# A change to a kernel

A Trainium2 kernel in Tile. Each change is traced through the code before it is run; then its result is given, and at the end why.

## The inputs

From the reference program:

~~~python
D_MODEL = 1024
BATCH = 1
SEQ = 256
DEPTH = 2
N_META = 16
HG_HEADS = 8
HG_DK = 128
HG_DV = D_MODEL // HG_HEADS
HG_DIM_K = HG_HEADS * HG_DK
HG_DIM_V = HG_HEADS * HG_DV
CHUNK = 16
PAD_FRONT = (-N_META) % CHUNK
CONV_DIM = D_MODEL
CONV_WIDTH = 31
D_FF = 2816
N_EXPERTS = 8
TOP_K = 2
D_FF_EXPERT = 3584
N_DENSE = (DEPTH + 1) // 2
N_MOE = DEPTH // 2
DN_ALPHA = (2 * DEPTH) ** 0.25
DN_BETA = (8 * DEPTH) ** -0.25
LN_EPS = 1e-5
RMS_EPS = 1e-6
OFF_Q = 0
OFF_F = OFF_Q + HG_DIM_K
OFF_I = OFF_F + HG_DIM_K
OFF_OG = OFF_I + HG_DIM_V
OFF_CV = OFF_OG + HG_DIM_V
OFF_CG = OFF_CV + CONV_DIM
OFF_GA = OFF_CG + CONV_DIM
OFF_GB = OFF_GA + D_MODEL
IN_COLS = OFF_GB + D_MODEL
kernel_name = "hgrn2_conformer_gated_moe_deepnorm"
~~~

The reference program's inputs, by name, type and shape:

~~~text
x: float32 [1, 256, 1024]
meta_tokens: float32 [16, 1024]
ln_in_g: float32 [1024]
ln_in_b: float32 [1024]
w_in: float32 [2, 1024, 8192]
lower_bounds: float32 [2, 1024]
hg_norm_g: float32 [2, 1024]
w_hg_out: float32 [2, 1024, 1024]
conv_w: float32 [2, 31, 1024]
conv_b: float32 [2, 1024]
conv_ln_g: float32 [2, 1024]
conv_ln_b: float32 [2, 1024]
w_conv_out: float32 [2, 1024, 1024]
w_out: float32 [2, 1024, 1024]
ln1_g: float32 [2, 1024]
ln1_b: float32 [2, 1024]
ffn_w_gate: float32 [1, 1024, 2816]
ffn_w_up: float32 [1, 1024, 2816]
ffn_w_down: float32 [1, 2816, 1024]
moe_router: float32 [1, 1024, 8]
moe_w_gate: float32 [1, 8, 1024, 3584]
moe_w_up: float32 [1, 8, 1024, 3584]
moe_w_down: float32 [1, 8, 3584, 1024]
ln2_g: float32 [2, 1024]
ln2_b: float32 [2, 1024]
~~~

## The kernel

This version passes the check below. Parts that the changes do not touch are left out, as marked.

~~~python
from contextlib import ExitStack
import concourse.bass as bass
import concourse.tile as tile
from concourse import mybir
from concourse.masks import make_identity
F32 = mybir.dt.float32
F32R = mybir.dt.float32r
I32 = mybir.dt.int32
U8 = mybir.dt.uint8
AF = mybir.ActivationFunctionType
ALU = mybir.AluOpType
AX = mybir.AxisListType
PSUM = bass.MemoryType.PSUM
P = 128
D = 1024
KB = D // P
NM = 16
S = 256
T = NM + S
# ... lines 20 to 23 left out
NE = 8
FFE = 3584
# ... lines 26 to 29 left out
CW = 256
CAP = 128
VECS = ["ln_in_g", "ln_in_b", "lower_bounds", "hg_norm_g", "conv_b", "conv_ln_g", "conv_ln_b",
        "ln1_g", "ln1_b", "ln2_g", "ln2_b"]
def f32(ap):
    return ap.bitcast(F32)
# ... lines 36 to 58 left out
    def activation(self, out, in_, func, **k):
        need = self.SETS.get(func)
        if need and need != self.now:
            self.eng.preload_act_table_set(need)
            self.now = need
        return self.eng.activation(out, in_, func, **k)
class Trunk:
    def __init__(self, ctx, tc, I, out, dbg=None):
        self.ctx, self.tc, self.nc, self.I, self.out = ctx, tc, tc.nc, I, out
        self.dbg = dbg or {}
        pool = lambda name, bufs, **k: ctx.enter_context(tc.tile_pool(name=name, bufs=bufs, **k))
# ... lines 70 to 72 left out
        self.hs = pool("halves", 17)
        self.tp = pool("temps", 6)
        self.sp = pool("small", 2)
        self.dp = tc.tile_pool(name="mixer", bufs=1)
        self.mp = None
        self.ps = pool("psum", 3, space=PSUM)
# ... lines 79 to 81 left out
        self.stream, self.fill, self.pend = [], [], []
        self.t_pe = self.t_dve = 0.0
        self.V = Priced(self.nc.vector, self)
        self.A = Tables(self.nc.scalar)
    def name(self, s="t"):
        self.n += 1
        return f"{s}{self.n}"
    def half(self, n, dt=F32, nm="hs", k=4):
        return self.hs.tile([P, k, n], dt, tag="hs", name=self.name(nm))
    def wide(self, n):
        return self.hs.tile([P, 4, n], F32, tag="wide", name=self.name("wide"), bufs=2)
    def halves(self, n, dt=F32, nm="hs"):
        return Halves([self.half(n, dt, nm), self.half(n, dt, nm)])
    def tmp(self, shape, dt=F32):
        return self.tp.tile(shape, dt, tag="tmp", name=self.name("tmp"))
    def mm(self, shape=(P, 512)):
        return self.ps.tile(list(shape), F32, tag="mm", name=self.name("mm"))
    def ca(self, shape=(P, 512)):
        return self.pc.tile(list(shape), F32, tag="ca", name=self.name("ca"))
    def st(self, shape=(P, 512)):
        return self.pst.tile(list(shape), F32, tag="st", name=self.name("st"))
    def pump(self):
        if self.stream:
            try:
                next(self.stream[0])
            except StopIteration:
                self.stream.pop(0)
        self.t_dve = max(self.t_dve, self.t_pe - 6.0)
        while self.fill and self.t_dve < self.t_pe:
            try:
                next(self.fill[0])
            except StopIteration:
                self.fill.pop(0)
    def drain(self, fill=True):
        while self.stream:
            try:
                next(self.stream[0])
            except StopIteration:
                self.stream.pop(0)
        while fill and self.fill:
            try:
                next(self.fill[0])
            except StopIteration:
                self.fill.pop(0)
    def flush(self):
        pend, self.pend = self.pend, []
        for f in pend:
            f()
# ... lines 130 to 132 left out
    def dumph(self, name, hv, n, lo=None):
        if name in self.dbg:
            for i in range(2):
# ... lines 136 to 138 left out
                if lo is not None:
                    self.nc.vector.tensor_tensor(t, a, f32(lo.t[i]), op=ALU.add)
# ... lines 141 to 143 left out
    def split(self, hi, lo, src, eng=None):
        self.A.activation(hi, src, AF.Copy)
        (eng or self.V).tensor_tensor(lo, src, f32(hi), op=ALU.subtract)
    def plan(self):
        I = self.I
# ... lines 149 to 151 left out
        def layer(l):
            wi = I["w_in"][l]
            mat = {n: (wi, i * D) for i, n in enumerate(["Q", "F", "I", "OG", "CV", "CG", "GA", "GB"])}
            mat["CO"], mat["HO"], mat["WO"] = [(I[n][l], 0) for n in ("w_conv_out", "w_hg_out", "w_out")]
            for n, j in self.order:
                w, c = mat[n]
                u.append(cols(w, c + j * CW))
# ... lines 159 to 163 left out
        for j in range(FF // CW):
            u.append(cols(I["ffn_w_gate"][0], j * CW))
            u.append(cols(I["ffn_w_up"][0], j * CW))
        wd = I["ffn_w_down"][0]
        for c in range(4):
            for a, b in ((0, 8), (8, 16), (16, 22)):
                u.append(wd[a * P:b * P, c * CW:(c + 1) * CW].rearrange("(k p) n -> p k n", p=P))
# ... lines 171 to 175 left out
    def load_ahead(self, upto):
        while len(self.loaded) < min(upto, len(self.units)):
            src = self.units[len(self.loaded)]
            t = self.rawp.tile([P, 2048], F32, tag="raw", name=self.name("raw"))
            k, n = src.shape[1], src.shape[2]
            v = t[:, :k * n].rearrange("p (k n) -> p k n", k=k)
            self.nc.sync.dma_start(v, src)
            self.loaded.append((t, k, n))
    def prep(self, upto):
        while len(self.ready) < min(upto, len(self.units)):
# ... lines 186 to 193 left out
            self.ready.append([a[:, :m].rearrange("p (k n) -> p k n", k=k) for a in (hi, lo)])
# ... lines 195 to 202 left out
    def gemm(self, x, lo, n, evac, psums=None, start=True, stop=True, kmap=None, kouter=False):
# ... lines 204 to 207 left out
        ps = psums or [self.mm((P, n)) for _ in range(2)]
        its = [(i, c) for i in range(k) for c in range(2)] if kouter else [(i, c) for c in range(2) for i in range(k)]
        for j, (i, c) in enumerate(its):
            xh, xl = x[0].blk(kmap[i], lo, lo + n), x[1].blk(kmap[i], lo, lo + n)
            a = slice(c * P, (c + 1) * P)
            first, last = start and i == 0, stop and i == k - 1
            nc.tensor.matmul(ps[c], whi[:, i, a], xh, start=first, stop=False)
            nc.tensor.matmul(ps[c], whi[:, i, a], xl, start=False, stop=False)
            nc.tensor.matmul(ps[c], wlo[:, i, a], xh, start=False, stop=last)
            self.t_pe += 3 * n * 0.000427
            if j == k - 1:
                self.flush()
# ... lines 220 to 222 left out
        if evac:
            self.pend.append(lambda: evac(ps))
        return ps
    def consts(self):
        nc, cp, I = self.nc, self.cp, self.I
        self.ident = cp.tile([P, P], F32, name="ident")
        make_identity(nc, self.ident)
        self.ones = cp.tile([P, P], F32, name="ones")
        nc.vector.memset(self.ones, 1.0 / D)
# ... lines 232 to 236 left out
    def level_masks(self):
        nc, cp = self.nc, self.cp
        self.masks = {}
        for h in (0, 1, 2, 4, 8, 16, 32, 64):
            f = self.tmp([P, P])
            if h == 0:
                nc.vector.tensor_copy(f, self.ident)
# ... lines 244 to 255 left out
    def params(self):
        nc, cp, I = self.nc, self.cp, self.I
        rows = self.tmp([P, P])
# ... lines 259 to 273 left out
        pt = self.st()
        nc.tensor.transpose(pt[:, :P], rows, self.ident)
        self.cols = cp.tile([P, P], F32, name="cols")
        nc.vector.tensor_copy(self.cols, pt[:, :P])
        self.cw = []
        for l in range(2):
            a = I["conv_w"][l].rearrange("j (b p) -> (j b) p", p=P)
            t0, t1 = self.tmp([P, P]), self.tmp([P, P])
            nc.scalar.dma_start(t0, a[0:P])
            nc.scalar.dma_start(t1[:120], a[P:248])
            pt = self.st()
            nc.tensor.transpose(pt[:, 0:P], t0, self.ident)
            nc.tensor.transpose(pt[:, P:248], t1[:120], self.ident[:120, :120])
            c = cp.tile([P, TAPS, KB], F32, name=f"cw{l}")
            nc.vector.tensor_copy(c.rearrange("p j b -> p (j b)"), pt[:, :248])
            self.cw.append(c)
    def col(self, nm, b, l=0):
        i = self.colix[nm] + l * KB + b
        return self.cols[:, i:i + 1]
    def lower_bound(self):
# ... lines 294 to 303 left out
        v.tensor_tensor(s, e0, e1, op=ALU.add)
        v.reciprocal(s, s)
        v.tensor_tensor(p0, e0, s, op=ALU.mult)
        v.tensor_tensor(e1, e1, s, op=ALU.mult)
        v.tensor_tensor(lb, p0, e1, op=ALU.add)
# ... lines 309 to 311 left out
        v.tensor_tensor(z, lb, has, op=ALU.mult)
        v.tensor_scalar(m, has, -1.0, 1.0, op0=ALU.mult, op1=ALU.add)
        v.tensor_tensor(z, z, m, op=ALU.add)
        self.A.activation(z, z, AF.Ln)
        v.tensor_scalar(m, m, -1e30, None, op0=ALU.mult)
        v.tensor_tensor(c[:, 0, :], z, m, op=ALU.add)
        v.tensor_scalar(c[:, 1, :], lb, -1.0, 1.0, op0=ALU.mult, op1=ALU.add)
# ... lines 319 to 325 left out
    def tok_stats(self, t, k):
        nc = self.nc
        st = self.sp.tile([P, 2, 6], F32, tag="bst", name=self.name("bst"))
        for c in range(2):
            nc.vector.bn_stats(st[:k, c, :], t[:k, c * 512:(c + 1) * 512])
        mv = self.sp.tile([P, 2], F32, tag="bmv", name=self.name("bmv"))
        nc.vector.bn_aggr(mv[:k], st[:k].rearrange("p c s -> p (c s)"))
        return mv, self.rstd_col(mv, k)
    def load_tokens(self):
        nc, I = self.nc, self.I
        x, m = I["x"][0], I["meta_tokens"]
        self.xt = []
        for i, (a, k) in enumerate(((0, 128), (128, 128), (256, 16))):
            t = self.hs.tile([P, D], F32, tag="hs", name=self.name("xt"))
# ... lines 340 to 344 left out
            self.xt.append((t, a, k))
    def input_norm(self):
        nc = self.nc
        for t, a, k in self.xt:
            mv, r = self.tok_stats(t, k)
            nc.vector.tensor_scalar(t[:k], t[:k], mv[:k, 0:1], r[:k], op0=ALU.subtract, op1=ALU.mult)
        hi, lo = self.halves(T, F32R, "h_hi"), self.halves(T, F32R, "h_lo")
        for b in range(KB):
            pt = self.mm((P, T))
            for t, a, k in self.xt:
                nc.tensor.transpose(pt[:, a:a + k], t[:k, b * P:(b + 1) * P], self.ident[:k, :k])
            f = self.tmp([P, T])
            nc.vector.tensor_scalar(f, pt, self.col("ln_in_g", b), self.col("ln_in_b", b),
                                    op0=ALU.mult, op1=ALU.add)
            self.split(hi.blk(b), lo.blk(b), f)
        return hi, lo
    def norm_sums(self, s, r, first, eng=None):
        nc = self.nc
        s1, s2 = s
        if first:
            self.A.activation(s1, r, AF.Copy)
            self.A.activation(s2, r, AF.Square)
        else:
            q = self.tmp(list(r.shape))
            self.A.activation(q, r, AF.Square)
            eng = eng or self.V
            eng.tensor_tensor(s1, s1, r, op=ALU.add)
            eng.tensor_tensor(s2, s2, q, op=ALU.add)
    def new_sums(self, n):
        t = self.tp.tile([P, 2, n], F32, tag="sums", name=self.name("sums"), bufs=1)
        return t[:, 0, :], t[:, 1, :]
    def norm_stats(self, s, n):
        nc = self.nc
        mu, e2 = self.st((P, n)), self.st((P, n))
        nc.tensor.matmul(mu, self.ones, s[0], start=True, stop=True)
        nc.tensor.matmul(e2, self.ones, s[1], start=True, stop=True)
        v = self.tmp([P, n])
# ... lines 382 to 384 left out
        rs = self.tp.tile([P, n], F32, tag="rstd", name=self.name("rstd"), bufs=1)
        self.A.activation(v, v, AF.Ln, bias=self.eps[:, 0:1])
        self.A.activation(rs, v, AF.Exp, scale=-0.5)
        return mu, rs
    def normed(self, r, mu, rs):
        t = self.tmp(list(r.shape))
        self.V.tensor_tensor(t, r, mu, op=ALU.subtract)
        self.V.tensor_tensor(t, t, rs, op=ALU.mult)
        return t
    def post_norm(self, r, s, g, b):
# ... lines 395 to 397 left out
        for i in range(KB):
            t = self.normed(r.blk(i), mu, rs)
            f = self.tmp([P, T])
# ... lines 401 to 403 left out
    def residual(self, r, h, ps, i, s):
        t = self.tmp([P, T])
        self.V.scalar_tensor_tensor(t, f32(h[1].blk(i)), ALPHA, ps, op0=ALU.mult, op1=ALU.add)
        self.V.scalar_tensor_tensor(r.blk(i), f32(h[0].blk(i)), ALPHA, t, op0=ALU.mult, op1=ALU.add)
        self.norm_sums(s, r.blk(i), i == 0)
    def conv(self, l, u, ready, s, t0, n, out):
        nc = self.nc
        cw = self.cw[l]
        for j in range(4):
# ... lines 413 to 415 left out
            acc = [self.st((P, n)) for _ in range(2)]
            for tap in range(TAPS):
                for c in range(2):
                    b = 2 * j + c
                    src = u.blk(b, t0 + tap, t0 + tap + n)
                    w = cw[:, tap, b:b + 1]
                    if tap == 0:
                        self.V.tensor_scalar(acc[c], src, w, self.col("conv_b", b, l), op0=ALU.mult, op1=ALU.add)
                    else:
                        self.V.scalar_tensor_tensor(acc[c], src, w, acc[c], op0=ALU.mult, op1=ALU.add)
                yield
            for c in range(2):
                b = 2 * j + c
                y = u.blk(b, 0, n)
                self.A.activation(y, acc[c], AF.Copy)
# ... lines 431 to 435 left out
        for b in range(KB):
            t = self.normed(u.blk(b, 0, n), mu, rs)
            f = self.tmp([P, n])
# ... lines 439 to 441 left out
    def forget(self, l, ps, j, c, k):
        nc, V = self.nc, self.V
        e = self.tmp([P, 2, T])
        z = self.tmp([P, 2, T])
        for i in range(2):
            self.A.activation(e[:, i, :], ps[i], AF.Abs)
        self.A.activation(e, e, AF.Exp, scale=-1.0)
        self.A.activation(e, e, AF.Ln, bias=1.0)
        b0 = 2 * j % 4
        cc, kk = c[:, b0:b0 + 2, :], k[:, b0:b0 + 2, :]
        w = None
        if l == 1:
            w = self.tmp([P, 2, T])
# ... lines 455 to 459 left out
        self.A.activation(kk, z, AF.Exp)
        if l == 0:
            return
        e = self.tmp([P, 2, T])
        self.A.activation(e, w, AF.Abs)
        self.A.activation(e, e, AF.Exp, scale=-1.0)
        self.A.activation(e, e, AF.Ln, bias=1.0)
        for i in range(2):
            b = 2 * j + i
            V.tensor_scalar(kk[:, i, :], kk[:, i, :], self.omlb[:, b:b + 1], None, op0=ALU.mult)
        V.scalar_tensor_tensor(w, w, 0.0, e, op0=ALU.max, op1=ALU.add)
        V.tensor_tensor(cc, cc, w, op=ALU.add)
    def values(self, ps, j):
        nc = self.nc
        for i in range(2):
            self.A.activation(self.itmp[i][:, :T], ps[i], AF.Copy)
        def turn():
            for i in range(2):
                pt = self.ca()
                for a in range(3):
                    nc.tensor.transpose(pt[:, a * P:(a + 1) * P], self.itmp[i][:, a * P:(a + 1) * P], self.ident)
                self.A.activation(self.v[:, :, 2 * j + i, :], pt[:, :384].rearrange("p (a v) -> p a v", a=3), AF.Copy)
        self.pend.append(turn)
    def attention(self, hf, c, k, q):
# ... lines 484 to 486 left out
        kq = [self.half(T, nm="kq") for _ in range(2)]
        banks = {}
        def mm_level(lev, ks, qs, tail):
            b = banks[lev] = []
            for blk in range(2):
                p = self.ca((P, 4, P))
# ... lines 493 to 495 left out
                b.append(p)
            self.t_pe += 1.8
            if tail:
                p = self.ca((P, 4, NM))
                for i in range(4):
                    nc.tensor.matmul(p[:NM, i, :], ks[:, i, S:T], qs[:, i, S:T], start=True, stop=True)
                b.append(p)
                self.t_pe += 0.35
        def keep(lev, h):
            b = banks.pop(lev)
            m = self.masks[h]
            for p, dst in zip(b, (a0[:, :, 0:P], a1[:, :, 0:P])):
                V.copy_predicated(dst, m[:, None, :].to_broadcast([P, 4, P]), p)
            if len(b) == 3:
                V.copy_predicated(a2, m[:NM, None, :NM].to_broadcast([NM, 4, NM]), b[2][:NM])
        def level(lev, h):
# ... lines 512 to 519 left out
            (cl, cr), (kl, _), (_, qr), (tl, tr) = parts(c), parts(k), parts(q), parts(t)
            last = (cl[:, :, h - 1:h] if h <= 8 else cl[:, :, :, h - 1:h]).to_broadcast(list(cl.shape))
            def one():
                if h > 1:
                    V.tensor_tensor(tl, last, cl, op=ALU.subtract)
# ... lines 525 to 527 left out
                else:
                    self.A.activation(tl, kl, AF.Copy)
            def two():
                V.tensor_tensor(cr, cr, last, op=ALU.add)
                V.tensor_tensor(tr, tr, qr, op=ALU.mult)
                if h > 1:
                    V.tensor_tensor(tl, tl, kl, op=ALU.mult)
            return one, two, lambda: mm_level(lev, t, t, h <= 8), lambda: keep(lev, h)
        def join_128(lev):
            t = kq[lev % 2]
            last = c[:, :, P - 1:P].to_broadcast([P, 4, P])
            def one():
                V.tensor_tensor(t[:, :, :P], last, c[:, :, :P], op=ALU.subtract)
                self.A.activation(t[:, :, P:T], c[:, :, P:T], AF.Exp)
                self.A.activation(t[:, :, :P], t[:, :, :P], AF.Exp)
            def two():
                V.tensor_tensor(c[:, :, P:S], c[:, :, P:S], last, op=ALU.add)
                V.tensor_tensor(t[:, :, P:T], t[:, :, P:T], q[:, :, P:T], op=ALU.mult)
                V.tensor_tensor(t[:, :, :P], t[:, :, :P], k[:, :, :P], op=ALU.mult)
            def three():
                p = self.ca((P, 4, P))
# ... lines 549 to 551 left out
                banks[lev] = p
            return one, two, three, lambda: self.A.activation(a0[:, :, P:2 * P], banks.pop(lev), AF.Copy)
        def join_256(lev):
            t, tq = kq[lev % 2], kq[1 - lev % 2]
            last = c[:, :, S - 1:S].to_broadcast([P, 4, S])
            def one():
                V.tensor_tensor(t[:, :, :S], last, c[:, :, :S], op=ALU.subtract)
                self.A.activation(t[:, :, :S], t[:, :, :S], AF.Exp)
            def two():
                V.tensor_tensor(t[:, :, :S], t[:, :, :S], k[:, :, :S], op=ALU.mult)
            def three():
                p = self.ca((P, 2, 4, NM))
# ... lines 564 to 568 left out
                banks[lev] = p
            def four():
                p = banks.pop(lev)
                V.tensor_copy(a0[:, :, S:T], p[:, 0])
                V.tensor_copy(a1[:, :, P:P + NM], p[:, 1])
            return one, two, three, four
        none = lambda: None
        steps = [(none, none, lambda: mm_level(-1, k, q, True), lambda: keep(-1, 0))]
        steps += [level(i, h) for i, h in enumerate((1, 2, 4, 8, 16, 32, 64))]
# ... lines 578 to 590 left out
    def heads(self, sog, o, t0, n):
        nc, V = self.nc, self.V
        prev = None
        for hd in range(NH + 1):
            if prev:
                ph, pp, sq = prev
                ms = self.ca((P, n))
                nc.tensor.matmul(ms, self.ones_h, sq, start=True, stop=True)
            cur = None
            if hd < NH:
                p = self.ca((P, T))
# ... lines 602 to 606 left out
            if prev:
                rs = self.tmp([P, n])
                self.A.activation(rs, ms, AF.Ln, bias=self.eps[:, 1:2])
                self.A.activation(rs, rs, AF.Exp, scale=-0.5)
                f = self.tmp([P, n])
                V.tensor_tensor(f, pp[:, t0:T], rs, op=ALU.mult)
                V.tensor_tensor(f, f, sog.blk(ph), op=ALU.mult)
                self.split(o[0].blk(ph), o[1].blk(ph), f)
            prev = None
            if cur:
                sq = self.tmp([P, n])
# ... lines 618 to 620 left out
    def mixer(self, l, h):
# ... lines 622 to 625 left out
        u = Halves([self.wide(T + PADL) for _ in range(2)])
# ... lines 627 to 629 left out
        self.fill.append(self.conv(l, u, ready, self.new_sums(n), t0, n, yc))
        c = Halves([None, None])
        k, q = Halves([None, None]), Halves([None, None])
        sg = {}
        def gate(ps, j):
            sg[j] = self.tmp([P, 2, T])
            for i in range(2):
                self.A.activation(sg[j][:, i, :], ps[i], AF.Sigmoid)
        def value(ps, j):
            for i in range(2):
                V.tensor_tensor(u.blk(2 * j + i, PADL, T + PADL), ps[i], sg[j][:, i, :], op=ALU.mult)
            ready.add(j)
        def copy_out(dst, fn=None):
            def f(ps, j):
                for i in range(2):
                    self.A.activation(dst.blk(2 * j + i), ps[i], AF.Copy)
# ... lines 646 to 653 left out
        def qfi(hf):
# ... lines 655 to 662 left out
            if hf == 0:
                self.flush()
                for nm, x in (("c", c), ("k", k), ("q", q)):
                    self.dumph(f"{nm}{l}", Halves([x.t[0], x.t[0]]), T)
            self.pend.append(lambda: self.stream.append(self.attention(hf, c.t[hf], k.t[hf], q.t[hf])))
# ... lines 668 to 673 left out
        def gained(hf):
            self.A.activation(sog.t[hf], sog.t[hf], AF.Silu)
            for b in range(4 * hf, 4 * hf + 4):
                self.A.activation(sog.blk(b), sog.blk(b), AF.Copy, scale=self.col("hg_norm_g", b, l))
# ... lines 678 to 685 left out
        while self.fill:
            try:
                next(self.fill[0])
            except StopIteration:
                self.fill.pop(0)
        self.dumph(f"yc{l}", yc[0], n, yc[1])
        o = self.halves(n, F32R, "o_hi"), self.halves(n, F32R, "o_lo")
        self.stream.append(self.heads(sog, o, t0, n))
        def conv_out(ps, j):
            for i in range(2):
                b = 2 * j + i
                V.tensor_tensor(m.blk(b), m.blk(b), ps[i], op=ALU.mult)
        for j in range(4):
            self.gemm(yc, 0, n, lambda ps, j=j: conv_out(ps, j))
        self.flush()
# ... lines 701 to 703 left out
        def merge(ps, j):
            for i in range(2):
                b = 2 * j + i
                f = self.tmp([P, n])
                V.tensor_tensor(f, ga.blk(b), ps[i], op=ALU.mult)
                V.tensor_tensor(f, f, m.blk(b), op=ALU.add)
# ... lines 710 to 712 left out
        self.flush()
        self.dumph(f"mx{l}", mx[0], n, mx[1])
        return mx
    def out_proj0(self, h, mx):
        r, s = Halves([self.wide(T) for _ in range(2)]), self.new_sums(T)
        def evac(ps, j):
            for i in range(2):
                self.residual(r, h, ps[i], 2 * j + i, s)
        for j in range(4):
            self.gemm(mx, 0, T, lambda ps, j=j: evac(ps, j), kouter=j == 0)
        self.flush()
        return self.post_norm(r, s, "ln1_g", "ln1_b")
    def ffn(self, h):
        nc, V = self.nc, self.V
        nb = FF // P
        gh = [self.half(T, F32R, "f_hi") for _ in range((nb + 3) // 4)]
        gl = [self.half(T, F32R, "f_lo") for _ in range((nb + 3) // 4)]
        hid = Halves(gh), Halves(gl)
        gs = {}
        def gate(ps, j):
            gs[j] = self.tmp([P, 2, T])
            for i in range(2):
                self.A.activation(gs[j][:, i, :], ps[i], AF.Silu)
        def up(ps, j):
            f = self.tmp([P, 2, T])
            for i in range(2):
                b = 2 * j + i
                V.tensor_tensor(f[:, i, :], gs[j][:, i, :], ps[i], op=ALU.mult)
                self.split(hid[0].blk(b), hid[1].blk(b), f[:, i, :])
        for j in range(FF // CW):
            self.gemm(h, 0, T, lambda ps, j=j: gate(ps, j), kouter=j == 0)
            self.gemm(h, 0, T, lambda ps, j=j: up(ps, j))
        self.flush()
        r, s = Halves([self.wide(T) for _ in range(2)]), self.new_sums(T)
        def evac(ps, c):
            for i in range(2):
                self.residual(r, h, ps[i], 2 * c + i, s)
        for c in range(4):
            ps = None
            for a, b in ((0, 8), (8, 16), (16, 22)):
                ps = self.gemm(hid, 0, T, (lambda ps, c=c: evac(ps, c)) if b == 22 else None, psums=ps,
                               start=a == 0, stop=b == 22, kmap=list(range(a, b)), kouter=c == 0)
        self.flush()
        return self.post_norm(r, s, "ln2_g", "ln2_b")
    def bcast_rows(self, *names):
# ... lines 758 to 764 stand in the diff
        nc = self.nc
        mv, rs = self.tok_stats(r, P)
        nc.vector.tensor_scalar(r, r, mv[:, 0:1], rs, op0=ALU.subtract, op1=ALU.mult)
        nc.vector.tensor_tensor(r, r, self.gb[g], op=ALU.mult)
        nc.vector.tensor_tensor(r, r, self.gb[b], op=ALU.add)
    def residual_tok(self, h):
        nc = self.nc
        res = [self.hs.tile([P, D], F32, tag="wide", name=self.name("res"), bufs=2) for _ in range(2)]
        for b in range(KB):
            f = self.tmp([P, S])
            nc.vector.tensor_tensor(f, f32(h[0].blk(b, NM, T)), f32(h[1].blk(b, NM, T)), op=ALU.add)
            pt = self.ca()
            for tt in range(2):
                nc.tensor.transpose(pt[:, tt * P:(tt + 1) * P], f[:, tt * P:(tt + 1) * P], self.ident)
            for tt in range(2):
                self.A.activation(res[tt][:, b * P:(b + 1) * P], pt[:, tt * P:(tt + 1) * P], AF.Copy, scale=ALPHA)
        return res
    def out_proj1(self, mx, res):
        nc = self.nc
        def evac(ps, j):
            for tt in range(2):
                v = res[tt][:, j * CW:(j + 1) * CW]
                nc.vector.tensor_tensor(v, ps[tt], v, op=ALU.add)
        for j in range(4):
            whi, wlo = self.unit()
            ps = []
            for tt in range(2):
                p = self.mm((P, CW))
                for k in range(KB):
                    a = mx[0].blk(k, tt * P, (tt + 1) * P), mx[1].blk(k, tt * P, (tt + 1) * P)
                    nc.tensor.matmul(p, a[0], whi[:, k, :], start=k == 0, stop=False)
                    nc.tensor.matmul(p, a[0], wlo[:, k, :], start=False, stop=False)
                    nc.tensor.matmul(p, a[1], whi[:, k, :], start=False, stop=k == KB - 1)
                ps.append(p)
            self.flush()
            self.prep(self.used + 2)
            self.pend.append(lambda ps=ps, j=j: evac(ps, j))
        self.flush()
        for tt in range(2):
            self.tok_norm(res[tt], "ln1_g", "ln1_b")
        return res
    def moe_consts(self):
        nc, cp, I = self.nc, self.cp, self.I
        self.iota = cp.tile([P, 2 * P], F32, name="iota")
        nc.gpsimd.iota(self.iota, pattern=[[1, 2 * P]], base=0, channel_multiplier=0, allow_small_or_imprecise_dtypes=True)
        self.before = cp.tile([P, P], F32, name="before")
# ... lines 811 to 815 left out
        self.tie = cp.tile([P, NE, NE], F32, name="tie")
        nc.gpsimd.memset(self.tie, 1.0)
        nc.gpsimd.affine_select(out=self.tie, in_=self.tie, compare_op=ALU.is_ge, fill=0.0, base=-1,
                                pattern=[[1, NE], [-1, NE]], channel_multiplier=0)
        self.rt = cp.tile([P, KB, NE], F32, name="rt")
        nc.gpsimd.dma_start(self.rt, I["moe_router"][0].rearrange("(k p) e -> p k e", p=P))
    def rank(self, out, x):
        v = self.nc.vector
        gt = self.tmp([P, NE, NE])
        eq = self.tmp([P, NE, NE])
        xj = x[:, None, :].to_broadcast([P, NE, NE])
        xe = x[:, :, None].to_broadcast([P, NE, NE])
        v.tensor_tensor(eq, xj, xe, op=ALU.is_equal)
        v.tensor_tensor(gt, xj, xe, op=ALU.is_gt)
        v.tensor_tensor(eq, eq, self.tie, op=ALU.mult)
        v.tensor_tensor(gt, gt, eq, op=ALU.add)
        v.tensor_reduce(out, gt, axis=AX.X, op=ALU.add)
    def route(self, ht):
        nc, cp = self.nc, self.cp
        v = nc.vector
        lp = self.st((P, 2, NE))
        for tt in range(2):
            for g in range(2):
                pt = self.ca((P, 4, P))
                for i in range(4):
                    k = 4 * g + i
                    nc.tensor.transpose(pt[:, i, :], ht[tt][:, k * P:(k + 1) * P], self.ident)
                hT = self.tmp([P, 4, P])
                if g:
                    self.A.activation(hT, pt, AF.Copy)
                else:
                    v.tensor_copy(hT, pt)
                for i in range(4):
                    nc.tensor.matmul(lp[:, tt, :], hT[:, i, :], self.rt[:, 4 * g + i, :],
                                     start=g + i == 0, stop=g == 1 and i == 3)
        small = lambda nm, sh: cp.tile(sh, F32, name=nm)
        lg, rk, sel = small("lg", [P, 2, NE]), small("rk", [P, 2, NE]), small("sel", [P, 2, NE])
        v.tensor_copy(lg, lp)
        for tt in range(2):
            self.rank(rk[:, tt], lg[:, tt])
        v.tensor_scalar(sel, rk, 1.5, None, op0=ALU.is_lt)
        pp = self.st((P, 3, NE))
# ... lines 858 to 862 left out
        cnt, er = small("cnt", [P, NE]), small("er", [P, NE])
        v.tensor_copy(cnt, pp[:, 2, :])
        self.rank(er, cnt)
        at = small("at", [P, NE, NE])
        v.tensor_tensor(at, er[:, None, :].to_broadcast([P, NE, NE]),
                        self.iota[:, :NE, None].to_broadcast([P, NE, NE]), op=ALU.is_equal)
        def sorted_by_count(out, x):
            t = self.tmp([P, NE, NE])
            v.tensor_tensor(t, at, x[:, None, :].to_broadcast([P, NE, NE]), op=ALU.mult)
            v.tensor_reduce(out, t, axis=AX.X, op=ALU.add)
        ei, n = small("ei", [P, 2, NE]), cp.tile([P, 2, NE], I32, name="ein")
        sorted_by_count(ei[:, 0], self.iota[:, :NE])
        v.tensor_copy(n[:, 0], ei[:, 0])
        self.expert = [nc.values_load(n[0:1, 0, p:p + 1], engines=[mybir.EngineType.SP], min_val=0, max_val=NE - 1)
                       for p in range(NE)]
        key, self.key = small("key", [P, 2, NE]), small("keyp", [P, 2, NE])
        v.scalar_tensor_tensor(key, pp[:, 0:2, :], 1.0, sel, op0=ALU.add, op1=ALU.mult)
        v.tensor_scalar(key, key, -1.0, None, op0=ALU.add)
        for tt in range(2):
            sorted_by_count(self.key[:, tt], key[:, tt])
        self.prep_moe = lambda: self.gates(lg, sel, sorted_by_count)
        sorted_by_count(ei[:, 1], cnt)
        v.tensor_copy(n[:, 1], ei[:, 1])
        self.count = n[:, 1]
    def gates(self, lg, sel, sorted_by_count):
        nc, v = self.nc, self.nc.vector
        small = lambda nm, sh: self.cp.tile(sh, F32, name=nm)
        mx, ex, sm = small("mx", [P, 2]), small("ex", [P, 2, NE]), small("sm", [P, 2])
        v.tensor_reduce(mx, lg, axis=AX.X, op=ALU.max)
        v.tensor_tensor(ex, lg, mx[:, :, None].to_broadcast([P, 2, NE]), op=ALU.subtract)
        self.A.activation(ex, ex, AF.Exp)
        v.tensor_tensor(ex, ex, sel, op=ALU.mult)
        v.tensor_reduce(sm, ex, axis=AX.X, op=ALU.add)
        v.reciprocal(sm, sm)
        v.tensor_tensor(ex, ex, sm[:, :, None].to_broadcast([P, 2, NE]), op=ALU.mult)
        self.gate = small("gatep", [P, 2, NE])
        for tt in range(2):
            sorted_by_count(self.gate[:, tt], ex[:, tt])
    def moe_units(self, seq):
        I = self.I
        G = FFE // 512
        u = []
        for kind, p, g in seq:
            e = bass.ds(self.expert[p], 1)
            for h in range(2):
                if kind == "d":
                    r = (4 * g + 2 * h) * P
                    src = I["moe_w_down"][0, e, r:r + 2 * P, :]
                else:
                    src = I["moe_w_gate" if kind == "g" else "moe_w_up"][0, e, 4 * h * P:(4 * h + 4) * P, g * 512:(g + 1) * 512]
# ... lines 913 to 926 stand in the diff
            for i, p in enumerate(ps):
                self.nc.vector.tensor_scalar(oh[:, tt, i, :], self.iota[:, :width], key[:, tt, p:p + 1], None,
                                             op0=ALU.is_equal)
        return oh
# ... lines 931 to 963 stand in the diff
                f()
        else:
            self.tasks += todo
# ... lines 967 to 976 stand in the diff
        if kind != "d":
            x = self.x[p][0]
            banks = [self.mm((P, 512)) for _ in range(2 if wide else 1)]
        if kind == "d":
            fh, fl = self.hid.pop((p, g))
        for h in range(2):
            whi, wlo = self.unit()
            if kind == "d":
                for j, y in enumerate(self.y[p]):
                    for i in range(2):
                        b = 2 * h + i
# ... lines 988 to 994 stand in the diff
            else:
                for j in range(4 if wide else 1):
                    for i in range(4):
                        a, b = x[0](4 * h + i), x[1](4 * h + i)
                        first, last = h == 0 and i == 0, h == 1 and i == 3
                        if wide:
                            dst = banks[j // 2][:, (j % 2) * CW:(j % 2 + 1) * CW]
                            w = slice(j * P, (j + 1) * P)
                            first = first and j % 2 == 0
                            nc.tensor.matmul(dst, whi[:, i, w], a, start=first, stop=False, skip_group_check=True)
                            nc.tensor.matmul(dst, whi[:, i, w], b, start=False, stop=False, skip_group_check=True)
                            nc.tensor.matmul(dst, wlo[:, i, w], a, start=False, stop=last, skip_group_check=True)
                        else:
                            nc.tensor.matmul(banks[0], a, whi[:, i, :], start=first, stop=False)
                            nc.tensor.matmul(banks[0], a, wlo[:, i, :], start=False, stop=False)
                            nc.tensor.matmul(banks[0], b, whi[:, i, :], start=False, stop=last)
            if h == 0:
                self.flush()
            self.prep(self.used + 2)
        if kind == "g":
# ... lines 1015 to 1035 stand in the diff
                self.hid[p, g] = fh, fl
# ... lines 1037 to 1043 stand in the diff
                pt = self.ca((P, 4, P))
                for i in range(4):
                    nc.tensor.transpose(pt[:, i, :], f[:, i * P:(i + 1) * P], self.ident)
                def split():
                    self.split(fh, fl, pt)
# ... lines 1049 to 1054 stand in the diff
        _, box, i = self.x[p]
        oh = box["oh"]
# ... lines 1057 to 1075 stand in the diff
                z = self.ca((P, 512))
                k = 0
                for j in range(m):
                    for part in parts[j]:
                        nc.tensor.matmul(z, ot[:, j, tt, :], part[:, w], start=k == 0, stop=k == 2 * m - 1)
                        k += 1
                a = self.acc[tt][:, w]
# ... lines 1083 to 1101 stand in the diff
            if self.tasks:
# ... lines 1103 to 1112 stand in the diff
            for tt in range(2):
                self.split(hh[tt], hl[tt], ht[tt])
# ... lines 1115 to 1126 stand in the diff
        self.wide = set()
        def rest(p):
            self.gather([p], key2, CAP, now=True)
            seq = self.moe_seq([p])
            self.units += self.moe_units(seq)
            self.moe_run(seq, {})
        n1 = nc.values_load(self.count[0:1, 1:2], min_val=0, max_val=S)
        with self.tc.If(n1 > CAP):
            rest(1)
            n2 = nc.values_load(self.count[0:1, 2:3], min_val=0, max_val=S)
            with self.tc.If(n2 > CAP):
                rest(2)
        for tt in range(2):
            self.tok_norm(ht[tt], "ln2_g", "ln2_b")
            nc.sync.dma_start(self.out[0, tt * P:(tt + 1) * P, :], ht[tt])
    def run(self):
        nc, cp = self.nc, self.cp
        self.plan()
        self.load_tokens()
        self.load_ahead(3)
        self.consts()
        self.params()
        h = self.input_norm()
        self.dumph("h0", h[0], T, h[1])
        self.lower_bound()
        self.level_masks()
        dp = self.dp.__enter__()
        self.v = dp.tile([P, 3, NH, P], F32, name="v")
        self.att0 = dp.tile([P, NH, T], F32, name="att0")
        self.att1 = dp.tile([P, NH, P + NM], F32, name="att1")
        self.att2 = dp.tile([NM, NH, NM], F32, name="att2")
        for t in (self.att0, self.att1, self.att2):
            nc.gpsimd.memset(t, 0.0)
        self.itmp = [dp.tile([P, 384], F32, name=f"itmp{i}") for i in range(2)]
        for t in self.itmp:
            nc.gpsimd.memset(t[:, T:], 0.0)
        self.moe_consts()
        with self.tc.manual_schedule():
# ... lines 1165 to 1172 left out
        self.mp = self.ctx.enter_context(self.tc.tile_pool(name="moe", bufs=2))
        with self.tc.manual_schedule():
            self.bcast_rows("ln1_g", "ln1_b")
            ht = self.out_proj1(mx, self.residual_tok(h))
        for tt in range(2):
            self.dump(f"h3_{tt}", ht[tt])
        self.moe(ht)
def trunk(tc, I, out, dbg=None):
# ... lines 1181 to 1185 left out
def kernel(**inputs):
# ... lines 1187 to 1191 left out
    for name in _INS:
        a = np.ascontiguousarray(inputs[name])
        arrays[f"in_{name}_dram"] = a
        aps[name] = nc.dram_tensor(f"in_{name}_dram", a.shape, mybir.dt.from_np(a.dtype), kind="ExternalInput").ap()
    out = nc.dram_tensor("out_0_dram", (1, S, D), F32, kind="ExternalOutput").ap()
# ... lines 1197 to 1200 left out
~~~

## The check

Each version is built for the chip and then run in the instruction-level simulator with its race detector on. The run must end, and the outputs must be finite and agree with the reference within bounds. A version can fail by a data race, a semaphore race, a deadlock, NaN or inf, wrong values, a read of memory that it has not written, or a refusal by the build. The simulator fills memory that was never written with NaN and refuses most reads of bytes that still belong to an earlier tile. Tile gives a tile its slot at its first write; tiles of one tag take their slots in the order in which the code first writes them, while other ready work may be reordered; a deadlock over slots is found when the kernel is built.

## Change 1, to the kernel above

~~~diff
--- before.py
+++ after.py
@@ -758,7 +758,7 @@
         nc = self.nc
         self.gb = {}
         for nm in names:
-            t = self.mp.tile([P, D], F32, tag="gb", name=self.name("gb"))
+            t = self.four(F32)
             nc.gpsimd.dma_start(t, self.I[nm][1:2, :].to_broadcast([P, D]))
             self.gb[nm] = t
     def tok_norm(self, r, g, b):
@@ -913,14 +913,24 @@
                 u.append(src.rearrange("e (k p) n -> p (e k) n", p=P))
         return u
     @staticmethod
-    def moe_seq(positions):
+    def moe_seq(positions, wide=False):
         G = FFE // 512
-        seq, last = [], None
-        for p in positions:
+        seq = [("g", 0, 0), ("u", 0, 0)] if wide else []
+        held = [("d", 0, 0)] if wide else []
+        for n, p in enumerate(positions):
+            more = wide and n + 1 < G
             for g in range(G):
-                seq += [("g", p, g), ("u", p, g)] + ([("d", *last)] if last else [])
-                last = p, g
-        return seq + [("d", *last)]
+                seq += [("g", p, g)] + held + [("u", p, g)]
+                held = []
+                if g:
+                    seq.append(("d", p, g - 1))
+                if more and g == 2:
+                    seq.append(("g", 0, n + 1))
+            if more:
+                seq.append(("u", 0, n + 1))
+                held = [("d", 0, n + 1)]
+            seq.append(("d", p, G - 1))
+        return seq
     def one_hot(self, ps, key, width):
         oh = self.mp.tile([P, 2, len(ps), width], F32R, tag="oh", name=self.name("oh"), bufs=2)
         for tt in range(2):
@@ -931,33 +941,37 @@
     def gather(self, ps, key, width, now=False):
         nc = self.nc
         n = len(ps) * width
-        xs, box = [[None, None], [None, None]], {}
+        per = D // width
+        xs, box = {}, {}
         def tiles():
             box["oh"] = self.one_hot(ps, key, width)
-            for part in range(2):
-                for j in range(2):
-                    xs[part][j] = self.hs.tile([P, 4, n], F32R, tag="hs", name=self.name("xg"))
+            for p in ps:
+                for part in range(2):
+                    for j in range(KB // per):
+                        xs[p, part, j] = self.hs.tile([P, per, width], F32R, tag="hs", name=self.name("xg"))
         def slice_(kk, part):
             def f():
                 if kk + part == 0:
                     tiles()
                 src, oh = self.parts[part], box["oh"]
-                pt = self.ca((P, 2, n))
+                pt = self.ca((P, 2, len(ps), width))
                 for i in range(2):
                     k = 2 * kk + i
                     for tt in range(2):
-                        nc.tensor.matmul(pt[:, i, :], src[tt][:, k * P:(k + 1) * P], oh[:, tt], start=tt == 0, stop=tt == 1)
-                dst = xs[part][kk // 2][:, 2 * (kk % 2):2 * (kk % 2) + 2, :]
-                if part:
-                    self.pend.append(lambda: self.A.activation(dst, pt, AF.Copy))
-                else:
-                    self.pend.append(lambda: nc.vector.tensor_copy(dst, pt))
+                        nc.tensor.matmul(pt[:, i], src[tt][:, k * P:(k + 1) * P], oh[:, tt], start=tt == 0, stop=tt == 1)
+                def evac():
+                    for i, p in enumerate(ps):
+                        dst = xs[p, part, 2 * kk // per][:, 2 * kk % per:2 * kk % per + 2, :]
+                        if part:
+                            self.A.activation(dst, pt[:, :, i], AF.Copy)
+                        else:
+                            nc.vector.tensor_copy(dst, pt[:, :, i])
+                self.pend.append(evac)
                 if now:
                     self.flush()
             return f
         for i, p in enumerate(ps):
-            self.x[p] = [[lambda k, part=part, i=i: xs[part][k // 4][:, k % 4, i * width:(i + 1) * width]
-                          for part in range(2)], box, i]
+            self.x[p] = [[lambda k, part=part, p=p: xs[p, part, k // per][:, k % per, :] for part in range(2)], box, i]
         todo = [slice_(kk, part) for kk in range(4) for part in range(2)]
         if now:
             for f in todo:
@@ -967,10 +981,10 @@
     def moe_item(self, kind, p, g, wide):
         nc = self.nc
         G = FFE // 512
-        if kind == "d" and g == 0:
+        if kind == "d" and wide:
+            self.y[p] = [[self.ca((P, 512)) for _ in range(2)], [self.st((P, 512)) for _ in range(2)]]
+        elif kind == "d" and g == 0:
             self.y[p] = [[self.st((P, 512)) for _ in range(2)]]
-            if wide:
-                self.y[p].append([self.ca((P, 512)) for _ in range(2)])
         while kind == "d" and (p, g) not in self.hid:
             self.flush()
             self.second()
@@ -988,7 +1002,7 @@
                         w = slice(j * P, (j + 1) * P)
                         for c in range(2):
                             cc = slice(c * 512, (c + 1) * 512)
-                            first, last = g == 0 and b == 0, g == G - 1 and b == 3
+                            first, last = b == 0 and (wide or g == 0), b == 3 and (wide or g == G - 1)
                             nc.tensor.matmul(y[c], fh[:, b, w], whi[:, i, cc], start=first, stop=False)
                             nc.tensor.matmul(y[c], fh[:, b, w], wlo[:, i, cc], start=False, stop=False)
                             nc.tensor.matmul(y[c], fl[:, b, w], whi[:, i, cc], start=False, stop=last)
@@ -1015,21 +1029,36 @@
             self.pend.append(lambda: self.silu(p, g, banks))
         elif kind == "u":
             self.pend.append(lambda: self.times(p, g, banks, wide))
+        elif wide:
+            self.pend.append(lambda: self.gain(p, g, self.y[p]))
         elif g == G - 1:
             self.pend.append(lambda: self.finish(p))
+    def gain(self, p, g, ys):
+        if g == 0:
+            self.sum = [self.four(F32) for _ in ys]
+        for s, y in zip(self.sum, ys):
+            for c in range(2):
+                w = s[:, c * 512:(c + 1) * 512]
+                if g == 0:
+                    self.A.activation(w, y[c], AF.Copy)
+                else:
+                    self.nc.vector.tensor_tensor(w, w, y[c], op=ALU.add)
+        if g == FFE // 512 - 1:
+            self.y[p] = [[s[:, c * 512:(c + 1) * 512] for c in range(2)] for s in self.sum]
+            self.finish(p)
     def silu(self, p, g, banks):
         t = self.four(F32) if len(banks) == 2 else self.tmp([P, 512])
         for i, b in enumerate(banks):
             self.A.activation(t[:, i * 512:(i + 1) * 512], b, AF.Silu)
-        self.sg = t
+        self.sg[p] = t
     def four(self, dt):
-        return self.mp.tile([P, D], dt, tag="four", name=self.name("four"), bufs=4)
+        return self.mp.tile([P, D], dt, tag="four", name=self.name("four"), bufs=6)
     def times(self, p, g, banks, wide):
         nc = self.nc
         if wide:
             f = self.four(F32)
             for i, b in enumerate(banks):
-                nc.vector.tensor_tensor(f[:, i * 512:(i + 1) * 512], self.sg[:, i * 512:(i + 1) * 512], b, op=ALU.mult)
+                nc.vector.tensor_tensor(f[:, i * 512:(i + 1) * 512], self.sg[p][:, i * 512:(i + 1) * 512], b, op=ALU.mult)
             fh, fl = [self.hs.tile([P, 4, CW], F32R, tag="hs", name=self.name("fw")) for _ in range(2)]
             def split():
                 self.split(fh, fl, f.rearrange("p (b n) -> p b n", b=4))
@@ -1037,7 +1066,7 @@
             self.pend2.append(split)
         else:
             f = self.tmp([P, 512])
-            nc.vector.tensor_tensor(f, self.sg, banks[0], op=ALU.mult)
+            nc.vector.tensor_tensor(f, self.sg[p], banks[0], op=ALU.mult)
             fs = self.hs.tile([P, 2, 4, P], F32R, tag="hs", name=self.name("fs"))
             fh, fl = fs[:, 0], fs[:, 1]
             def turn():
@@ -1049,6 +1078,15 @@
                     self.hid[p, g] = fh, fl
                 self.pend.append(split)
             self.pend2.append(turn)
+    def turned(self, oh, i, m):
+        ot = self.tmp([P, m, 2, P], F32R)
+        def turn():
+            pt = self.ca((P, m, 2, P))
+            for j in range(m):
+                for tt in range(2):
+                    self.nc.tensor.transpose(pt[:, j, tt, :], f32(oh[:, tt, i, j * P:(j + 1) * P]), self.ident)
+            self.pend.append(lambda: self.A.activation(ot, pt, AF.Copy))
+        return ot, [turn]
     def finish(self, p):
         nc = self.nc
         ys = self.y.pop(p)
@@ -1057,19 +1095,14 @@
         width = oh.shape[3]
         parts = []
         for y in ys:
-            yh, yl = self.four(F32R), self.four(F32R)
+            yh, yl = [self.hs.tile([P, D], F32R, tag="hs", name=self.name("ys")) if len(ys) == 2 else self.four(F32R)
+                      for _ in range(2)]
             for c in range(2):
                 w = slice(c * 512, (c + 1) * 512)
                 self.split(yh[:, w], yl[:, w], y[c])
             parts.append((yh, yl))
         m = len(ys)
-        ot = self.tmp([P, m, 2, P], F32R)
-        def turn():
-            pt = self.ca((P, m, 2, P))
-            for j in range(m):
-                for tt in range(2):
-                    nc.tensor.transpose(pt[:, j, tt, :], f32(oh[:, tt, i, j * P:(j + 1) * P]), self.ident)
-            self.pend.append(lambda: self.A.activation(ot, pt, AF.Copy))
+        ot, todo = (self.ot.pop(p), []) if p in self.ot else self.turned(oh, i, m)
         def back(tt, c):
             def f():
                 w = slice(c * 512, (c + 1) * 512)
@@ -1083,19 +1116,22 @@
                 self.pend.append(lambda: nc.vector.scalar_tensor_tensor(a, z, self.gate[:, tt, p:p + 1], a,
                                                                         op0=ALU.mult, op1=ALU.add))
             return f
-        self.tasks = [turn] + [back(tt, c) for tt in range(2) for c in range(2)] + self.tasks
+        self.tasks = todo + [back(tt, c) for tt in range(2) for c in range(2)] + self.tasks
     def second(self):
         late, self.pend2 = self.pend2, []
         for f in late:
             f()
-    def moe_run(self, seq, start):
-        for kind, p, g in seq:
+    def moe_run(self, seq, start, ahead=0):
+        for n, (kind, p, g) in enumerate(seq):
             if kind == "g" and g == 0 and p in start:
                 start[p]()
             self.moe_item(kind, p, g, p in self.wide)
             self.second()
-            if self.tasks:
-                self.tasks.pop(0)()
+            for _ in range(4 if n < ahead else 1):
+                if self.tasks:
+                    self.tasks.pop(0)()
+                    if n < ahead:
+                        self.flush()
         while self.pend or self.pend2 or self.tasks:
             self.flush()
             self.second()
@@ -1103,10 +1139,10 @@
                 self.tasks.pop(0)()
     def moe(self, ht):
         nc = self.nc
-        self.x, self.y, self.hid, self.tasks, self.pend2, self.acc = {}, {}, {}, [], [], ht
+        self.x, self.y, self.hid, self.sg, self.tasks, self.pend2, self.acc = {}, {}, {}, {}, [], [], ht
         with self.tc.manual_schedule():
             self.route(ht)
-            seq = self.moe_seq(range(NE))
+            seq = self.moe_seq(range(1, NE), True)
             self.units += self.moe_units(seq)
             self.load_ahead(self.used + 3)
             hh, hl = [[self.hs.tile([P, D], F32R, tag="hs", name=self.name("hp")) for _ in range(2)] for _ in range(2)]
@@ -1115,12 +1151,16 @@
             self.parts = hh, hl
             self.wide = {0}
             self.gather([0], self.key, 2 * CAP, now=True)
+            ot, todo = self.turned(self.x[0][1]["oh"], 0, 2)
+            todo[0]()
+            self.ot = {0: ot}
             self.prep_moe()
             self.prep(self.used + 2)
             for tt in range(2):
                 nc.gpsimd.tensor_scalar(ht[tt], ht[tt], ALPHA, None, op0=ALU.mult)
-            pairs = {0: [1, 2], 2: [3, 4], 4: [5, 6], 6: [7]}
-            self.moe_run(seq, {p: (lambda q=q: self.gather(q, self.key, CAP)) for p, q in pairs.items()})
+            self.gather([1, 2], self.key, CAP)
+            pairs = {2: [3, 4], 4: [5, 6], 6: [7]}
+            self.moe_run(seq, {p: (lambda q=q: self.gather(q, self.key, CAP)) for p, q in pairs.items()}, 2)
             self.bcast_rows("ln2_g", "ln2_b")
         key2 = self.cp.tile([P, 2, NE], F32, name="key2")
         nc.vector.tensor_scalar(key2, self.key, -float(CAP), None, op0=ALU.add)
~~~

### Trace

1. The diff, hunk by hunk.
- `bcast_rows`: `gb` tiles move from tag `gb` to tag `four`.
- `moe_seq`: with `wide`, expert position 0 is spread between positions 1 to 7.
- `gather`: `xs` is keyed by (p, part, j), shape `[P, per, width]`, tag `hs`; `pt` becomes `[P,2,len(ps),width]` on tag `ca`.
- `moe_item`: wide `d` takes two `ca` and two `st` banks per call, with start/stop per call.
- `gain`: new SBUF sums, tag `four`. `sg` becomes a dict. `four` has 6 bufs.
- `turned`/`finish`: the transposed one-hot of position 0 is made early (tag `tmp`); wide `yh, yl` move to `hs`.
- `moe_run`: four tasks per item for the first two items. `moe`: `gather([1, 2])` is queued before the run.

2. Sequence. G = 3584//512 = 7. Start: g00, u00, g10, d00, u10, g11, u11, d10, g12, u12, d11, g01 (position 0, g=1), g13 and so on. End of p=1: g16, u16, d15, u(0,1), d16. Then g20, d(0,1), u20. n runs 0..6 and `more` holds for n=0..5, so g(0,k), u(0,k) exist for k=1..6. `held` emits d(0,6) after g(7,0). Each of 8×7 triples appears once. `moe_units(seq)` and `moe_run(seq, ...)` use the same list, so weights match. With `wide=False`, `rest` gets g, u, d(g-1), final d(6): complete.

3. Is `hid` ready at each d? u00's `times` is flushed by its first task, which appends `split` to `pend2`; `second()` after g10 runs it before d00. For k≥1, u(0,k) is followed by d(p,6), whose h=0 flush runs `times` and whose `second()` runs `split`. d(p,6) itself has its split flushed inside u(0,k). All are present.

4. Gather indices. Width 256: per=4, two tiles per part; kk=3 gives tile 6//4=1, rows 2:4. Width 128: per=8, one tile; kk=3 gives tile 0, rows 6:8. Reader `xs[p, part, k // per][:, k % per, :]` agrees. `pt[:, :, i]` is `[P,2,width]`, equal to `dst`. `pt` is 2×2×128×4 = 2048 B, or 2×1×256×4 = 2048 B: one bank. Each group closes before the next start in that bank, so bits cleared by a later `first_mm` harm no open sum, by the Trainium skill's PSUM page. The eight slices for [1,2] run four after g00 and four after u00, each flushed, so x[1] is written before g10.

5. PSUM `st`: does d(0,n) meet a live narrow y? y[1] lives from d10 to d16; `finish(1)` is flushed at h=0 of g20 and its `split` reads both banks. d(0,1) comes after. Its `gain` is flushed in u20, before d20. No overlap with an open accumulation, even if only two `st` slots exist.

6. PSUM `ca`: the buffer count is left out. The version above held two `ca` for y[0] while gather slices used another, so at least three exist. At d(0,1): the `pt` of finish(1)'s turn plus two y banks is three; the flush copies `pt` out, then `back` takes one, three again; u20's flush runs `gain`. `pend2` is empty around d(0,n), since the preceding u is u(0,n), already served. Fits three.
`mm`: g(0,k) writes two banks, then g(p,3) one: three. g00 is flushed by tasks before u00. No evacuation depends on the waiting matmul.

7. Accumulation flags: wide `first` is b==0 and `last` is b==3; b=2h+i covers 0..3. `gain` copies at g=0 and adds afterwards with one PSUM input and one SBUF input: legal for the Vector engine. Sum halves are all written at g=0, before any add.

8. Tag `four`, six slots. Long-lived: two sums. With them sg[0] and f: four live. With narrow `yh, yl`: four live; their four backs end around u(p+1,1), before g(0,k) at g=2. At the finish of 0: two sums plus those of finish(6): four. `ln1` rows are done before `moe`; `ln2` rows are written after the run, and `rest` adds two. The limit holds. Bytes: two `gb` slots of 4096 go (pool bufs 2), two `four` slots come: no growth.

9. Tag `hs`, 17 slots. Always hh/hl: 4. x0: 4 until u(0,6). During p=2: x2 2, x3/x4 4, giving 14, and `fs` at most 2: 16. Could hid(0,k)'s two coincide with that peak? At d(0,1) the queue still starts with finish(1)'s backs, so x3 is unwritten: 4+4+2+2 = 12. At the end of p=2, x2 is done: 4+4+4+2+1 = 15. finish(0) in u(7,0): 4 (hh/hl) + 2 (x7) + 4 = 10, with hid(0,6) already read. Each new `xs` is at most 4096 B, under the 4352 B slot.

10. Tag `oh`, two slots. If oh0 were still needed at finish(0), creating oh[3,4] would close a cycle. `todo[0]()` reads oh0 up front and finish takes `self.ot.pop(p)`, using only `oh.shape[3]`. oh12 is last read in finish(2)'s turn, around p=3; oh56 is created in p=4. Two suffice.

11. Tag `tmp`, six slots. ot0 stays from g00's flush to finish(0). Others: ot(p) 1, sg 1 to 2, f 1. At most five. ot0's copy is pended and flushed in g00, long before its `back` reads. `self.gate` is written by `prep_moe()` before the run. Separate `sg[p]` entries stop the narrow silu from replacing sg[0], which waits from g(0,k) to u(0,k).

12. Late binding: `lambda: self.gain(p, g, self.y[p])` runs in the next item, before y[0] is renewed. At g=6 the sums replace y[0], so `finish` gets a two-entry list with `[c]` halves; hence m=2, and `len(ys) == 2` picks `hs`. In `rest`, `self.ot` is an empty dict and `turned` is used.

13. Weighing: no certain or possible fault was met. The riskiest change is slot pressure; the early `todo[0]()` with `self.ot.pop(p)` avoids the cycle over tag `oh`, and the flush of `finish(p)` in g(p+1,0) ahead of d(0,n) keeps the `st` banks apart. The unseen `ca` and raw-weight counts leave some doubt. Forecast: it should pass.

Verdict before the run: it passes the check (chance of passing: 86 in 100).

### Result

The version passed the check.

## Why change 1 passed

A near version deadlocked:

~~~text
DeadlockException: Deadlock detected!
Tile xg1221_10310 (needed by I-10466, InstTensorCopy from kernel.py::968) is waiting for a slot of tag 'hs' of pool 'halves' (bufs=17); all of that tag's slots are held by hp1178_10092, hp1179_10093, hp1180_10094, hp1181_10095, xg1183_10103, xg1184_10104, xg1185_10105, xg1186_10106, xg1187_10107, xg1188_10108, xg1189_10109, xg1190_10110, xg1216_10305, xg1217_10306, xg1218_10307, xg1220_10309, xg1222_10311.
Tile ca1243_10481 (needed by I-10482, InstMatmult from kernel.py::961) is waiting for a slot of tag 'ca' of pool 'psumc' (bufs=3); all of that tag's slots are held by ca1237_10455, ca1241_10467, ca1242_10474.
[cut]
~~~

From that version to this one (the hunks that bear on the fault; 5 others are left out):

~~~diff
--- before.py
+++ after.py
@@ -942,5 +942,5 @@
         nc = self.nc
         n = len(ps) * width
-        per = 2 * P * 4 // width // 2
+        per = D // width
         xs, box = {}, {}
         def tiles():
~~~

The place where the near version ran out was tag `hs` with its 17 slots. `per = D // width` keeps it within that. At width 256 it gives 4, so position 0 needs 2 parts × 2 tiles = 4. At width 128 it gives 8, so the pair [1, 2] needs 2 × 2 × 1 = 4. With the four `hp` tiles that is 12 when the first pair is gathered.

The near version's `2 * P * 4 // width // 2` gives 2 and 4: 8 tiles for position 0 and 8 for the pair, 20 with `hp`. Its message lists exactly 4 `hp`, `xg1183` to `xg1190`, and five more `xg`: 17. The blocked `InstTensorCopy` fits the part-0 copy of the slice with kk = 2, the fifth in the queue: `xg1217` is placed and `xg1221` finds no slot. Position 0's tiles are read until u(0,6), which comes after this gather in program order, so none is freed. The `ca` wait is likely a consequence of that stalled evacuation.

The deciding rule is in the message and Tile's slot rule: a first write needs a free slot of its tag. The build stopped there, so no program reached a chip. Five other differing hunks are not printed, so what they change or prevent cannot be read here.

The trace in hindsight. The forecast was right. Step 9 decided it: it counts four tiles for x0 and two per narrow position, and its totals 12, 14, 16, 15 and 10 recount correctly against 17 slots. Step 6 rested on an unseen `ca` count and inferred at least three; the message prints `bufs=3`, which settles it. Step 5 met the unseen `st` count by assuming only two slots. The raw-weight doubt of step 13 is settled only as far as this version's pass. Step 10's cycle over `oh` is sound reasoning, but no run shown here tests it.

To carry over. When a change stretches one expert's tiles across the whole run and reshapes the gathered tiles, count tiles per tag from the split factor at each width, and add every long-lived holder before the first new write.
